# A change to a kernel

A Trainium2 kernel in raw Bass. Each change is traced through the code before it is run; then its result is given, and at the end why.

## The inputs

From the reference program:

~~~python
D_MODEL = 1024
BATCH = 1
SEQ = 512
DEPTH = 2
DEC_BATCH = 8
DEC_SEQ = 1
PAST_LEN = 4096
PAGE_SIZE = 128
N_EVEN = (DEPTH + 1) // 2
N_ODD = DEPTH // 2
EPS = 1e-6
A_HEADS = 4
A_WIDTH = D_MODEL // 2
A_DK = A_WIDTH // A_HEADS
A_DV = A_DK
A_CONV = 4
A_CHUNK = 64
B_HEAD = 64
B_WIDTH = D_MODEL // 2
B_HEADS = B_WIDTH // B_HEAD
B_LORA_W = 64
B_LORA_A = 64
B_LORA_G = 128
B_SHIFT_WIDTH = 3 * B_WIDTH + B_LORA_W + B_LORA_A + B_LORA_G
B_LN_EPS = 64e-5
EVEN_PROJ = 4 * A_WIDTH + 2 * A_HEADS + B_SHIFT_WIDTH
C_DK = 128
C_DV = 128
C_HEADS = D_MODEL // C_DK
C_WIDTH = C_HEADS * C_DK
C_CHUNK = 32
P_HEADS = 8
P_NKEYS = 128
P_NEXPERTS = P_NKEYS * P_NKEYS
P_DKEY = 256
P_TOPK = 16
P_BLOCK = 64
kernel_name = 'hybrid_mlstm_rwkv7_hgrn2_peer_step'
~~~

The reference program's inputs, by name, type and shape:

~~~text
x_prompt: float32 [1, 512, 1024]
x_sample: float32 [8, 1, 1024]
c_prompt: float32 [1, 1024]
c_sample: float32 [8, 1024]
state_mlstm_C: float32 [1, 8, 4, 128, 128]
state_mlstm_n: float32 [1, 8, 4, 128]
state_mlstm_m: float32 [1, 8, 4]
state_mlstm_conv: float32 [1, 8, 3, 1024]
state_rwkv_S: float32 [1, 8, 8, 64, 64]
state_rwkv_shift: float32 [1, 8, 1, 1792]
state_hgrn_S: float32 [1, 8, 8, 128, 128]
norm_mix_g: float32 [2, 1024]
norm_ffn_g: float32 [2, 1024]
norm_final_g: float32 [1024]
ada_w: float32 [2, 1024, 6144]
ada_b: float32 [2, 6144]
even_w_in: float32 [1, 1024, 3848]
even_w_out: float32 [1, 1024, 1024]
mlstm_conv_w: float32 [1, 4, 1024]
mlstm_conv_b: float32 [1, 1024]
mlstm_gate_b: float32 [1, 8]
mlstm_norm_g: float32 [1, 512]
rwkv_mu: float32 [1, 1792]
rwkv_w0: float32 [1, 512]
rwkv_w2: float32 [1, 64, 512]
rwkv_a0: float32 [1, 512]
rwkv_a2: float32 [1, 64, 512]
rwkv_g2: float32 [1, 128, 512]
rwkv_k_k: float32 [1, 512]
rwkv_k_a: float32 [1, 512]
rwkv_r_k: float32 [1, 512]
rwkv_ln_g: float32 [1, 512]
rwkv_ln_b: float32 [1, 512]
odd_w_in: float32 [1, 1024, 4096]
odd_w_out: float32 [1, 1024, 1024]
hgrn_lb_logits: float32 [1, 1024]
hgrn_norm_g: float32 [1, 128]
peer_w_q: float32 [2, 1024, 2048]
peer_keys: float32 [2, 8, 2, 128, 128]
peer_u: float32 [2, 16384, 1024]
peer_v: float32 [2, 16384, 1024]
~~~

## The kernel

This version passes the check below. Parts that the changes do not touch are left out, as marked.

~~~python
from contextlib import ExitStack
import numpy as np
import concourse.bass as bass
from concourse import mybir
from concourse.alu_op_type import AluOpType as ALU
ACT = mybir.ActivationFunctionType
AX = mybir.AxisListType.X
F32 = mybir.dt.float32
F32R = mybir.dt.float32r
U32 = mybir.dt.uint32
P = 128
D = 1024
# ... lines 13 to 32 left out
        self.sem = s.ctx.enter_context(s.nc.semaphore(name))
        self.base = 0
    def at(self, n):
        return self.base + n
    def close(self, n):
        self.base += n
# ... lines 39 to 45 left out
class Arena:
# ... lines 47 to 51 left out
        for i, (at, size) in enumerate(self.free):
# ... lines 53 to 62 left out
        for i, (at, size) in enumerate(self.free):
# ... lines 64 to 68 left out
    def give(self, place):
        self.free = sorted([f for f in self.free if f[1]] + [place])
        merged = []
        for at, n in self.free:
            if merged and merged[-1][0] + merged[-1][1] == at:
                merged[-1] = (merged[-1][0], merged[-1][1] + n)
            else:
                merged.append((at, n))
        self.free = merged
class Buffers:
# ... lines 79 to 84 left out
    def take_parts(self, s, name, *shape):
        used = int(np.prod(shape)) - (NP - N if shape[-1] == NP else 0)
        at, n = self.arena.place(used)
        ap = s.nc.alloc_sbuf_tensor_at(name, [P, *shape], F32R, offset=s.arena_base + 4 * at)[:]
        self.places.append((ap, (at, n)))
        return ap
    def last(self, s, name, *shape):
        (at, size), n = self.arena.free[-1], int(np.prod(shape))
# ... lines 93 to 101 left out
def tiles_stage(s, groups, banks=1, begin=None):
# ... lines 103 to 106 left out
    for _, who, _ in groups:
        count[who] += 1
        place.append(count[who])
# ... lines 110 to 166 left out
        for at, a, z in self.blocks[b]:
# ... lines 168 to 173 left out
        b, at = self.units[i]
# ... lines 175 to 186 left out
    def close(self):
        s = self.s
        s.w_high.close(len(self.units))
        s.w_low.close(len(self.units))
        for r in range(RAW):
            s.weights[r].close(sum(16 * len(pieces) for b, pieces in enumerate(self.blocks) if b % RAW == r))
def split_stage(s, proj, groups, normed, ahead=None, pool_first=None, dve_first=None, dve_later=None, scaled_here=False, drained=None, act_each=None, dve_each=None, dve_lag=0, sp_each=None):
# ... lines 194 to 199 left out
    for i, (unit, _, who, _) in enumerate(groups):
        count[who] += 1
        place.append(count[who])
        if unit is not None:
            assert unit == len(through)
            through.append(i + 1)
# ... lines 206 to 427 left out
        for src, at in pieces:
# ... lines 429 to 445 left out
        at = 0
# ... lines 447 to 452 left out
def load_rows(s, mods):
    nc, io = s.nc, s.io
    rows, xtok = s.rows, s.xtok
    def put(name, src, at=0):
# ... lines 457 to 515 left out
    for k in range(DT):
        groups.append(transposes(s, [(xtok[:, i, k * P:(k + 1) * P], i * P) for i in range(TT)], "dve",
                                 lambda eng, ps, k=k: copy(eng, nc, s.x[:, k, 0:T], ps[:, 0:T])))
    groups.append(transposes(s, [(xtok[0:B, TT, k * P:(k + 1) * P], k * B) for k in range(DT)], "dve",
# ... lines 520 to 600 left out
    def close(self):
        s = self.s
        for sem in (s.mod_made, s.mod_kept, s.mod_turned, s.mod_done):
            sem.close(self.count)
        for slot in range(self.slots):
            s.mod_loaded[slot].close(16 * len(range(slot, self.count, self.slots)))
def mix_norm(s, layer, proj, mods):
    nc = s.nc
    ps, x, h = s.ps, s.x, s.h
# ... lines 610 to 675 left out
    for sem, n in ((s.sq_ready, DT), (s.sq_paired, DT // 2), (s.sum_ready, 1), (s.root_ready, 2), (s.xn_ready, DT), (s.gain_ready, 1),
                   (s.folded, 1)):
# ... lines 678 to 686 left out
class SideMods:
# ... lines 688 to 691 left out
    def make_group(self, j, index):
# ... lines 693 to 702 left out
        self.makes.append(index)
# ... lines 704 to 727 left out
    def close(self):
        for x in range(2):
            self.there[x].close(16 * len(range(x, len(self.makes), 2)))
# ... lines 731 to 763 left out
def even_projection(s, e):
# ... lines 765 to 806 left out
    at = {}
    for unit, (fill, who, drain) in enumerate(big):
        at[unit] = len(groups)
        groups.append((unit, fill, who, drain))
        if 9 <= unit < 13:
            k = unit - 9
            groups.append(turned_tile(s, at[unit - 1], e.stage[:, k % 2, :], e.v, k * P, other(k)))
        for j in range(SIDE_UNITS):
            if make_after[j] == unit - 1:
                groups.append(e.side.turn_group(j))
        for j in range(SIDE_UNITS):
            if make_after[j] == unit:
                groups.append(e.side.make_group(j, len(groups)))
# ... lines 820 to 856 left out
    def between(dve, i):
# ... lines 858 to 862 left out
        if i == chain_at[0]:
            steps.append(gate_chain(s, e, dve))
# ... lines 865 to 883 left out
    ps, rw = s.ps, e.rw
    heads = lambda ap: ap.rearrange("p (h t) -> p h t", h=AH)
    at = lambda h: slice(h * P, (h + 1) * P)
# ... lines 887 to 1134 left out
    for sem in (s.ml_rows, s.ml_counted):
        sem.close(1)
    s.ml_asked.close(TT - 1)
    for sem in (s.ml_sums, s.ml_masked, s.ml_scored, s.ml_exped, s.ml_keyed, s.ml_outer, s.ml_carried, s.ml_read,
                s.ml_inverse, s.ml_spread, s.ml_kept, s.ml_done):
# ... lines 1140 to 1142 left out
    ps = s.ps
# ... lines 1144 to 1246 left out
        for quarter, (to, at) in quarters(s.h, s.x):
# ... lines 1248 to 1301 left out
    ps = s.ps
# ... lines 1303 to 1416 left out
    ps, xb = s.ps, e.xb
# ... lines 1418 to 1572 left out
    ps, xb = s.ps, e.xb
# ... lines 1574 to 1844 left out
    ps, xb = s.ps, e.xb
# ... lines 1846 to 1894 left out
    ps = s.ps
# ... lines 1896 to 1986 left out
    e.sprod = spare[:, 0:1024].rearrange("p (b i x) -> p b i x", b=2, i=2)
    e.sa = spare[:, 1024:1088].rearrange("p (b i a) -> p b i a", b=B, i=2)
    e.dr = spare[:, 1088:1120].rearrange("p (a b) -> p a b", a=4)
    e.brk = spare[:, 1120:1184].rearrange("p (i a b) -> p i a b", i=2, a=4)
    rwkv_samples(s, e)
    e.give(e.S, e.rows)
    e.cum, e.kh = e.take([P, 4, T], [P, 4, T])
    e.bh = s.h[:, 4:8, 0:T]
    e.ke, e.be = e.cum, e.b[:, :, 0:T]
    rwkv_decays(s, e)
    e.give(wmod, mrows)
    e.give(e.kk, e.ld, e.t1, e.t2, e.masks, e.mtmp, e.carry)
    half = [P, 2, 4, 64]
    e.AT, e.Bm, e.tok, e.LV, e.M = e.take([P, 4, 8, 64], [P, 4, 8, 64], [P, 2, 4, 256], half, half)
    e.X, e.M2, e.X2, e.M4, e.X4, e.M8 = e.take(half, half, half, half, half, half)
    e.R, e.R2, e.O1, e.O2, e.L2, e.GU = e.take(half, half, half, half, half, [P, 2, 4, P])
    rwkv_chunks(s, e)
    e.give(e.kt, e.cum, e.kh, e.b, e.tok, e.LV, e.M, e.X, e.M2, e.X2, e.M4, e.X4, e.M8, e.R, e.R2, e.O1, e.O2)
    e.give(e.L2, e.GU)
    e.Z, e.Zout = e.take([P, 4, 9, 64], [64, 8, 64])
    wmod, mrows = e.take([P, 3, DT, MU], [P, 2, MU])
    e.mods = Mods(s, 1, EARLY_MODS, 12, wmod, mrows, bank_pairs(0, 1, 2, 3, 12 - EARLY_MODS))
    rwkv_states(s, e)
    e.give(e.AT, e.Bm, e.Z, e.Zout)
    s.raw = s.bufs.take([P, RAW, DT, MU])
    e.t1, e.t2 = e.take(four, four)
    s.proj = Projection(s, s.io["even_w_out"][0], wide_blocks(0, D))
    rwkv_output(s, e)
    e.give()
HC = 2 * NH
HK = NH * TOPK
GT = 16
GJ = 8
TJ = 2
# ... lines 2021 to 2027 stand in the diff
U_PLACES, V_PLACES = 3, 4
QUADS = TD // 4
TILE_ORDER = (3, 0, 1, 2)
FIRST_QUADS = QUADS - 3 * P // 4
LEAD = 2
GATE_RING = 4
QUAD_RATE = 1.06
SPILL = 2
# ... lines 2036 to 2042 stand in the diff
    if n % TJ == 0:
        dve.wait_ge(q.u_loaded[slot].sem, q.u_loaded[slot].at(128 * (pair // 2 + 1)))
    if n >= 2:
        dve.wait_ge(q.u_high.sem, q.u_high.at(n - 1))
        dve.wait_ge(q.u_ready.sem, q.u_ready.at(n - 1))
    s.nc.vector.transpose(q.uT[:, n % 2].rearrange("p k (b e) -> p k b e", b=4),
                          q.u[:, slot, :, n % TJ, :].rearrange("p b (k i) -> p k b i", i=32)).then_inc(q.turned.sem, 1)
def high_u(s, q, act, n):
    act.wait_ge(q.turned.sem, q.turned.at(n + 1))
    if n >= 3:
        act.wait_ge(q.hidden_sum.sem, q.hidden_sum.at(n - 2))
    s.nc.scalar.copy(q.uTs[:, (n + 1) % 3, 0], q.uT[:, n % 2]).then_inc(q.u_high.sem, 1)
def low_u(s, q, pool, n):
    pool.wait_ge(q.u_high.sem, q.u_high.at(n + 1))
    s.nc.gpsimd.tensor_tensor(q.uTs[:, (n + 1) % 3, 1], q.uT[:, n % 2], q.uTs[:, (n + 1) % 3, 0].bitcast(F32),
                              ALU.subtract).then_inc(q.u_ready.sem, 1)
def load_u(s, q, sp, layer, pair):
    u_dram = s.io["peer_u"][layer].rearrange("(b p a j) (c f) -> a c p b j f", b=4, p=32, j=TJ, c=4)
    slot = pair % 2
    for j in range(TJ):
        for c in range(4):
            sp.dma_start(q.u[32 * c:32 * c + 32, slot, :, j, :], u_dram[pair, c][:, :, j]).then_inc(
                q.u_loaded[slot].sem, 16)
def high_q(s, q, act, i):
    act.wait_ge(q.wq_loaded[(i // 2) % WQ].sem, q.wq_loaded[(i // 2) % WQ].at(64 * (i // 2 // WQ + 1)))
    if i >= 3:
        act.wait_ge(q.asked.sem, q.asked.at(i - 2))
    s.nc.scalar.copy(q.uTs[:, i % 3, 0], q.wq[(i // 2) % WQ][:, :, (i % 2) * P:(i % 2 + 1) * P]).then_inc(q.wq_high.sem, 1)
def low_q(s, q, pool, i):
    pool.wait_ge(q.wq_high.sem, q.wq_high.at(i + 1))
    s.nc.gpsimd.tensor_tensor(
        q.uTs[:, i % 3, 1], q.wq[(i // 2) % WQ][:, :, (i % 2) * P:(i % 2 + 1) * P], q.uTs[:, i % 3, 0].bitcast(F32),
        ALU.subtract).then_inc(q.wq_low.sem, 1)
def load_w(s, q, sp, layer, b):
# ... lines 2077 to 2084 left out
    ps, x, h, hs = s.ps, s.x, s.h, q.hs
# ... lines 2086 to 2287 left out
    for sem, n in ((s.sq_ready, DT), (s.sq_paired, DT - 2), (s.sum_ready, 2), (s.root_ready, 3), (q.xn, 4), (q.h_made, 4), (q.h_side, 1),
                   (s.x_turned, 16 * 16), (q.hs_high, 2 * DT), (q.h_plain, DT - 4), (q.hs_low, DT), (q.keys_loaded, 16 * NH),
                   (q.keys_made, 4), (q.wq_high, HC), (q.wq_low, HC),
                   (q.keys_kept, 4), (q.asked, HC), (q.q_act, HC), (q.q_dve, HC), (q.sc_made, HC), (q.ss_made, 4), (q.ss_kept, 4), (q.hrow_made, 1), (q.hrow_kept, 1)):
# ... lines 2292 to 2328 left out
def peer_hidden(s, q, layer):
    nc = s.nc
    ps = s.ps
# ... lines 2332 to 2341 left out
    small_rows = [f32(q.hot[0:SMALL, i, 2]).rearrange("p t w -> p (t w)") for i in range(2)]
# ... lines 2343 to 2353 left out
    def routing(dve):
        v = nc.vector
        link = lambda ins: s.dve_chain.link(dve, ins)
        def sample_routing():
# ... lines 2358 to 2374 left out
            v.tensor_copy(q.best[0:n, 0], gate[:, 0, 0:1])
            v.tensor_copy(ab[:, 0], posa)
            link(v.tensor_copy(ab[:, 1], pos))
            v.tensor_scalar(gate[:, 0, :], gate[:, 0, :], q.best[0:n, 0, 0:1], None, ALU.subtract).then_inc(q.shifted.sem, 1)
# ... lines 2379 to 2388 left out
        def sample_sums():
# ... lines 2390 to 2394 left out
            link(v.tensor_reduce(q.best[0:n, 0, :], gate[:, 0, :], AX, ALU.add))
            link(v.reciprocal(q.best[0:n, 0], q.best[0:n, 0]))
            v.tensor_scalar(r.gate[:], gate[:, 0, :], q.best[0:n, 0, 0:1], None, ALU.mult).then_inc(q.s_picked.sem, 1)
# ... lines 2398 to 2435 left out
        for t, tile in enumerate(TILE_ORDER):
# ... lines 2437 to 2451 left out
            v.tensor_copy(q.best[:], q.gate[:, :, 0:1])
# ... lines 2453 to 2461 left out
            v.tensor_tensor(q.gate, q.gate, q.best[:].to_broadcast([P, NH, TOPK]),
# ... lines 2463 to 2470 left out
                yield 2.3
                link(v.tensor_tensor(eq4(q.cand[:]), eq4(q.cand[:]), found[:, c].unsqueeze(2).to_broadcast(four), ALU.mult))
                yield 2.3
                if c == 0 and t:
                    dve.wait_ge(q.picks_turned.sem, q.picks_turned.at(t))
                link(v.tensor_reduce(q.picked[:, c, :], q.cand[:].rearrange("p h (k a) -> p (h k) a", a=TOPK),
                                     AX, ALU.add))
                yield 2.3
            dve.wait_ge(q.exped.sem, q.exped.at(t + 1))
            link(v.tensor_reduce(q.best[:, :, 0], q.gate, AX, ALU.add))
            link(v.reciprocal(q.best[:], q.best[:]))
            v.tensor_tensor(q.picked[:, 2, :].rearrange("p (h k) -> p h k", h=NH), q.gate,
                            q.best[:].to_broadcast([P, NH, TOPK]), ALU.mult).then_inc(q.picks.sem, 1)
            pick_unit[t] = now[0]
            yield 1.0
            if t == 0:
                dve.wait_ge(q.picks.sem, q.picks.at(1))
                link(v.tensor_scalar(r.rowf, q.picked[:, 0, :], float(NK), float(layer * NK * NK), ALU.mult, ALU.add))
                for count, first, step in SETS:
                    own = slice(first, first + count)
                    for side in range(P // count):
                        to, of = slice(side * count, (side + 1) * count), slice(side * count, (side + 1) * count)
                        v.tensor_copy(r.tgate[to, step:step + count], q.picked[own, 2, of])
                        ins = v.tensor_tensor(r.rows[to, step:step + count], r.rowf[own, of], q.picked[own, 1, of], ALU.add)
                ins.then_inc(q.t_picked.sem, 1)
                unit["rows"] = now[0]
                yield 1.6
        unit["routed"] = now[0]
        yield from sample_routing()
        while len(settled) < TT:
            yield 0.0
        yield from sample_sums()
    settled = []
    def settle(dve, t):
# ... lines 2505 to 2510 stand in the diff
        dve.wait_ge(q.chosen.sem, q.chosen.at(t + 1))
        settled.append(t)
    def compare(dve, k):
        if k >= GATE_RING:
            dve.wait_ge(q.gates_made.sem, q.gates_made.at(k - GATE_RING + 1))
        eight = [P, 2, 4, P]
        nc.vector.tensor_tensor(f32(q.hot[:, k % GATE_RING, 0:2]), iota.unsqueeze(1).unsqueeze(1).to_broadcast(eight),
                                q.choice[:, 0:2, first_token(k):first_token(k) + 4].unsqueeze(3).to_broadcast(eight),
                                ALU.is_equal).then_inc(q.onehot.sem, 1)
    def gate_place(k):
        first = 4 * (k % 4)
        return gbuf[:, (k // 4) % 2].rearrange("p a t j -> p t a j")[:, first:first + 4]
    def row_dot(dve, j):
# ... lines 2524 to 2530 stand in the diff
    def gelu(act, n):
        act.wait_ge(q.hidden_sum.sem, q.hidden_sum.at(n + 1))
        if n >= 2:
            act.wait_ge(q.hid_stored[n % 2].sem, q.hid_stored[n % 2].at(16 * (n // 2)))
        nc.scalar.activation(q.hid[:, n % 2, :], ps[:, n % 2, 0:TD], ACT.Gelu_apprx_tanh).then_inc(q.gelu_ready.sem, 1)
    def weigh(act, k):
        act.wait_ge(q.onehot.sem, q.onehot.at(k + 1))
        for i in range(4):
            gate = f32(q.hot[:, k % GATE_RING, 1, i, :])
            ins = nc.scalar.mul(gate, gate, q.choice[:, 2, first_token(k) + i:first_token(k) + i + 1])
        ins.then_inc(q.weighed.sem, 1)
    def gates_out(act, k):
        group, part = k // 4, (k // 4) % 2
        if k % 4 == 0 and group >= 2:
            act.wait_ge(q.gates_stored[part].sem, q.gates_stored[part].at(16 * (group // 2)))
        act.wait_ge(q.gates_made.sem, q.gates_made.at(k + 1))
        nc.scalar.copy(gate_place(k), ps[:, 2 + k % 2, :].rearrange("p (t a j) -> p t a j", t=4, j=GJ)).then_inc(
            q.gates_copied.sem, 1)
    with nc.Block() as block:
        @block.vector
        def _(dve):
            s.dve_chain.link(dve, nc.vector.tensor_copy(iota, s.iota[:]))
            work = routing(dve)
            quads, due, dots, dots_due = 0, 0.0, 0, 0.0
            for n in range(NK):
                now[0] = n
                if n >= 2:
                    turn_u(s, q, dve, n)
                credit = UNIT_WORK
                for t in range(TT):
                    if pick_unit.get(t, NK) + 2 == n:
                        settle(dve, t)
                        credit -= 0.6
                due = min(due + QUAD_RATE, 2.0)
                while due >= 1.0 and quads < QUADS and quad_tile(quads) in settled:
                    compare(dve, quads)
                    quad_unit[quads] = n
# ... lines 2568 to 2580 stand in the diff
                while credit > 0:
                    spent = next(work, None)
                    if spent is None:
                        break
                    credit -= spent if spent > 0 else UNIT_WORK
            assert quads == QUADS and dots == GATHER_STEPS and row_unit[GATHER_STEPS - 1] <= DOTS_END
            assert next(work, None) is None
            gate_rows(s, q, dve, 0)
            low_w(s, q, dve, 0)
        for t in range(B):
            sum_unit[t] = unit["sums"] - 1 + t % 2 + 4 * (t // 2)
        @block.gpsimd
        def _(pool):
            for n in range(NK):
                if n >= 2:
                    low_u(s, q, pool, n)
                if n == NK - 1:
                    low_v(s, q, pool, 0)
                for t in range(B):
                    if n == (unit["gather"] + SAMPLE_STEP * t if t < 2 else dot_unit[t - 2] + 1):
                        if t < 2:
                            pool.wait_ge(q.s_turned.sem, q.s_turned.at(32))
                        else:
                            pool.wait_ge(q.s_dotted.sem, q.s_dotted.at(t - 1))
                        pool.indirect_dma_start(
                            out=rows_of[:, t % 2], out_offset=None, in_=u_rows,
                            in_offset=bass.IndirectOffsetOnAxis(ap=r.idxT[:, t:t + 1], axis=0)).then_inc(
                                q.us_loaded[t % 2].sem, 16)
                for t in range(B):
                    if n == (dot_unit[t + 6] + 1 if t < 2 else sum_unit[t - 2] + 3):
                        if t < 2:
                            pool.wait_ge(q.s_dotted.sem, q.s_dotted.at(t + 7))
                        else:
                            pool.wait_ge(q.s_summed.sem, q.s_summed.at(t - 1))
                        pool.indirect_dma_start(
# ... lines 2616 to 2618 left out
                for j in range(GATHER_STEPS):
                    if n == (unit["rows"] + 1 if j < U_PLACES else row_unit[j - U_PLACES] + 1):
                        if j == 0:
                            pool.wait_ge(q.t_picked.sem, q.t_picked.at(1))
                        if j >= U_PLACES:
                            pool.wait_ge(q.t_dotted.sem, q.t_dotted.at(j - U_PLACES + 1))
# ... lines 2625 to 2629 left out
        def _(pe):
            mm = nc.tensor.matmul
            for n in range(NK + LEAD + 1):
                if n == 1:
                    for k in range(DT):
                        for i, (first, last) in enumerate(((TD + SMALL, T), (TD, TD + SMALL))):
# ... lines 2636 to 2638 left out
                    ins.then_inc(q.t_turned.sem, 1)
                if n < NK:
# ... lines 2641 to 2643 left out
                    for k in range(DT):
                        for wp, xp in ((0, 0), (0, 1), (1, 0)):
                            ins = mm(ps[:, n % 2, 0:TD], q.uTs[:, (n + 1) % 3, wp, k, :], q.hs[:, xp, k, 0:TD],
                                     start=k == 0 and (wp, xp) == (0, 0), stop=k == DT - 1 and wp == 1)
                    ins.then_inc(q.hidden_sum.sem, 1)
                for t in range(TT):
                    if pick_unit[t] == n + 1 or (n == 0 and pick_unit[t] < 1):
                        pe.wait_ge(q.picks.sem, q.picks.at(t + 1))
                        if t:
                            pe.wait_ge(q.chosen.sem, q.chosen.at(t))
# ... lines 2654 to 2656 left out
                for t in range(B):
                    if sum_unit[t] == n:
                        if t == 0:
                            pe.wait_ge(q.s_weighted.sem, q.s_weighted.at(1))
                            pe.wait_ge(q.chosen.sem, q.chosen.at(TT))
# ... lines 2662 to 2671 left out
                for k in range(QUADS):
                    if quad_unit[k] == n + 1 or (n == 0 and quad_unit[k] < 1):
                        pe.wait_ge(q.weighed.sem, q.weighed.at(k + 1))
                        if k == 0:
                            pe.wait_ge(q.t_copied.sem, q.t_copied.at(3))
# ... lines 2677 to 2683 left out
        def _(act):
            for n in range(NK + LEAD + 2):
# ... lines 2686 to 2695 left out
                if row_unit[GATHER_STEPS - 1] == n + 1:
                    act.wait_ge(q.t_dotted.sem, q.t_dotted.at(GATHER_STEPS))
                    nc.scalar.activation(q.thid, q.thid, ACT.Gelu_apprx_tanh).then_inc(q.t_gelu.sem, 1)
                if n == 2:
                    act.wait_ge(q.t_turned.sem, q.t_turned.at(1))
                    for i in range(2):
                        ins = nc.scalar.copy(
                            small_rows[i].rearrange("p (a k i) -> p k a i", a=2, i=32),
                            ps[0:SMALL, 4:6, :].rearrange("p g (k a i) -> p (g k) a i", a=4, i=32)[:, :, 2 * i:2 * i + 2])
                    ins.then_inc(q.t_copied.sem, 1)
                    act.wait_ge(q.t_copied.sem, q.t_copied.at(1))
                    for side in range(P // LARGE):
                        part = slice(side * LARGE, (side + 1) * LARGE)
                        nc.scalar.copy(token_rows[part].rearrange("p (a k i) -> p k a i", a=4, i=32),
                                       ps[0:LARGE, 2:4, :].rearrange("p g (k a i) -> p (g k) a i", a=4, i=32)).then_inc(
                                           q.t_copied.sem, 1)
                if row_unit[LARGE - 1] == n:
                    act.wait_ge(q.t_dotted.sem, q.t_dotted.at(LARGE))
                    for side in range(P // SMALL):
                        part = slice(side * SMALL, (side + 1) * SMALL)
                        for i in range(2):
                            ins = nc.scalar.copy(token_rows[part, i * 512:(i + 1) * 512], small_rows[i])
                        ins.then_inc(q.t_copied.sem, 1)
# ... lines 2719 to 2732 left out
        def _(sp):
# ... lines 2734 to 2744 left out
            first_gates = max(unit["flat"], quad_unit[QUADS - 1], row_unit[GATHER_STEPS - 1]) + 3
            assert first_gates < NK - 2 * TJ
            for n in range(NK + 1):
# ... lines 2748 to 2768 left out
                    with nc.allow_non_contiguous_dma("a list of indices turned"):
                        sp.dma_start(r.idxT[:], s.pick_dram.rearrange("t p -> p t")).then_inc(q.s_turned.sem, 16)
                        sp.dma_start(r.gateT[:], s.pgate_dram.rearrange("t p -> p t")).then_inc(q.s_turned.sem, 16)
                for t in range(4):
                    if n == unit["gather"] + SAMPLE_STEP * t - 2:
                        sp.dma_start(xb_of[t], s.hrow_dram[t:t + 1, :].to_broadcast([P, D])).then_inc(q.xb_loaded[t].sem, 16)
                for t in range(4, B):
                    if n == dot_unit[t - 4]:
                        sp.wait_ge(q.s_dotted.sem, q.s_dotted.at(t - 3))
                        sp.dma_start(xb_of[t - 4], s.hrow_dram[t:t + 1, :].to_broadcast([P, D])).then_inc(
                            q.xb_loaded[t - 4].sem, 16)
                if n == first_gates:
                    for i in range(2):
                        sp.wait_ge(q.gates_stored[i].sem, q.gates_stored[i].at(16 * QUADS // 8))
                    sp.wait_ge(q.s_summed.sem, q.s_summed.at(B))
                    sp.wait_ge(q.t_dotted.sem, q.t_dotted.at(GATHER_STEPS))
                    sp.wait_ge(q.s_columns.sem, q.s_columns.at(1))
                    for part in range(2):
                        load_gates(s, q, sp, part)
                if n == NK - 4:
                    sp.wait_ge(q.turned.sem, q.turned.at(NK - TJ))
                    load_v(s, q, sp, layer, 0)
                if n == NK - 2:
                    sp.wait_ge(q.turned.sem, q.turned.at(NK))
                    load_v(s, q, sp, layer, 1)
                    sp.wait_ge(q.u_ready.sem, q.u_ready.at(NK - 1))
                    sp.wait_ge(q.hid_stored[0].sem, q.hid_stored[0].at(16))
                    load_hidden(s, q, sp, 0)
            sp.wait_ge(q.u_ready.sem, q.u_ready.at(NK))
            for n in range(1, 4):
                sp.wait_ge(q.hid_stored[n % 2].sem, q.hid_stored[n % 2].at(16 * (n // 2 + 1)))
                load_hidden(s, q, sp, n)
            for i in range(2):
                sp.wait_ge(q.hid_stored[i].sem, q.hid_stored[i].at(16 * NK // 2))
# ... lines 2803 to 2809 stand in the diff
                   (q.s_columns, 1)):
        sem.close(n)
    q.sc_loaded[0].close(16)
    q.hrow_stored.close(16)
    for i in range(4):
        q.xb_loaded[i].close(32)
    for i in range(2):
        q.us_loaded[i].close(64)
        q.vs_loaded[i].close(64)
    for i in range(U_PLACES):
        q.gu_loaded[i].close(16 * len(range(i, GATHER_STEPS, U_PLACES)))
    for i in range(2):
        q.ss_stored[i].close(32)
        q.u_loaded[i].close(128 * NK // TJ // 2)
        q.hid_stored[i].close(16 * NK // 2)
        q.gates_stored[i].close(16 * QUADS // 8)
def load_gates(s, q, sp, group):
    part = group % 2
    sp.dma_start(q.g[:, part], s.gate_dram[group]).then_inc(q.g_loaded[part].sem, 16)
def load_v(s, q, sp, layer, pair):
    v_dram = s.io["peer_v"][layer].rearrange("(i a j) d -> a i j d", a=NK // TJ, j=TJ)
    slot = pair % 3
    sp.dma_start(q.v[slot], v_dram[pair]).then_inc(q.v_loaded[slot].sem, 16)
def load_hidden(s, q, sp, n):
    sp.dma_start(q.hid_in[:, n % 4, 0:TD], s.hid_dram[n]).then_inc(q.hid_loaded[n % 4].sem, 16)
def high_v(s, q, act, n):
    slot = (n // TJ) % 3
    if n % TJ == 0:
        act.wait_ge(q.v_loaded[slot].sem, q.v_loaded[slot].at(16 * (n // (3 * TJ) + 1)))
    if n >= 3:
        act.wait_ge(q.out_sum.sem, q.out_sum.at(n - 2))
    s.nc.scalar.copy(q.vs[n % 3][:, 0], q.v[slot][:, n % TJ, :]).then_inc(q.v_high.sem, 1)
def low_v(s, q, eng, n):
    slot = (n // TJ) % 3
    eng.wait_ge(q.v_high.sem, q.v_high.at(n + 1))
    eng.tensor_tensor(q.vs[n % 3][:, 1], q.v[slot][:, n % TJ, :], q.vs[n % 3][:, 0].bitcast(F32),
                              ALU.subtract).then_inc(q.v_ready.sem, 1)
def gate_rows(s, q, dve, n):
    part = (n // GJ) % 2
    dve.wait_ge(q.hid_loaded[n % 4].sem, q.hid_loaded[n % 4].at(16 * (n // 4 + 1)))
    if n % GJ == 0:
        dve.wait_ge(q.g_loaded[part].sem, q.g_loaded[part].at(16 * (n // (2 * GJ) + 1)))
    if n >= 2:
        dve.wait_ge(q.w_ready.sem, q.w_ready.at(n - 1))
    s.nc.vector.tensor_tensor(q.w[n % 2], q.hid_in[:, n % 4, 0:TD], q.g[:, part, :, n % GJ], ALU.mult).then_inc(q.gated.sem, 1)
def high_w(s, q, act, n):
    act.wait_ge(q.gated.sem, q.gated.at(n + 1))
    s.nc.scalar.copy(q.ws[n % 3][:, 0, 0:TD], q.w[n % 2]).then_inc(q.w_high.sem, 1)
def low_w(s, q, eng, n):
    eng.wait_ge(q.w_high.sem, q.w_high.at(n + 1))
    eng.tensor_tensor(q.ws[n % 3][:, 1, 0:TD], q.w[n % 2], q.ws[n % 3][:, 0, 0:TD].bitcast(F32),
                              ALU.subtract).then_inc(q.w_ready.sem, 1)
def take_row(s, q, pool, layer, j):
    rows = s.io["peer_v"].rearrange("l e d -> (l e) d")
    if j >= V_PLACES:
        pool.wait_ge(q.t_summed.sem, q.t_summed.at(j - V_PLACES + 1))
    pool.indirect_dma_start(
        out=q.v_place[:, j % V_PLACES], out_offset=None, in_=rows,
        in_offset=bass.IndirectOffsetOnAxis(ap=q.rs.rows[:, j:j + 1], axis=0)).then_inc(q.gv_loaded[j % V_PLACES].sem, 16)
def add_row(s, q, dve, j):
    dve.wait_ge(q.gv_loaded[j % V_PLACES].sem, q.gv_loaded[j % V_PLACES].at(16 * (j // V_PLACES + 1)))
    weight = q.tweight[:, j:j + 1]
    total = q.row_sums[:, 0 if j < LARGE else 1]
    if j in (0, LARGE):
        s.nc.vector.tensor_scalar(total, q.v_place[:, j % V_PLACES], weight, None, ALU.mult).then_inc(q.t_summed.sem, 1)
        return
    dve.wait_ge(q.t_summed.sem, q.t_summed.at(j))
# ... lines 2877 to 2883 stand in the diff
def state_loads(layer, j):
    return sum(32 if layer or i < B else 64 for i in range(j % 4, j + 1, 4))
def state_stores(layer, j):
    return sum(16 if layer or i < B else 32 for i in range(j % 4, j + 1, 4))
def load_state(s, q, sp, layer, j):
    place, there = state_place(s, j), q.st_loaded[j % 4].sem
    if j >= 4:
        sp.wait_ge(q.st_stored[j % 4].sem, q.st_stored[j % 4].at(state_stores(layer, j - 4)))
    if layer:
        b, g = j // 2, j % 2
        sp.dma_start(place[:, 0:512].rearrange("p (h v) -> p h v", h=4),
                     s.io["state_hgrn_S"][0, b, 4 * g:4 * g + 4].rearrange("h k v -> k h v")).then_inc(there, 16)
        sp.dma_start(place[:, 512:1024], s.vrow_dram[b:b + 1, 512 * g:512 * g + 512].to_broadcast([P, 512])).then_inc(there, 16)
        return
    if j < B:
        sp.dma_start(place[:, 0:512].rearrange("p (h v) -> p h v", h=AH),
                     s.io["state_mlstm_C"][0, j].rearrange("h k v -> k h v")).then_inc(there, 16)
        sp.dma_start(place[:, 512:1024], s.vrow_dram[j:j + 1, 0:512].to_broadcast([P, 512])).then_inc(there, 16)
        return
    b = j - B
    for side in range(2):
        half = place[64 * side:64 * side + 64]
        sp.dma_start(half[:, 0:256].rearrange("v (a k) -> v a k", a=4),
                     s.io["state_rwkv_S"][0, b].rearrange("(a e) v k -> e v a k", e=2)[side]).then_inc(there, 16)
        sp.dma_start(half[:, 256:1024].rearrange("v (i k) -> v i k", k=64),
                     s.rrow_dram[b:b + 1, :, side, :].to_broadcast([64, 12, 64])).then_inc(there, 16)
def update_state(s, q, dve, layer, j):
    v, place = s.nc.vector, state_place(s, j)
    link = lambda ins: s.dve_chain.link(dve, ins)
    kept, kept2 = (s.cols[:, 2, 64 * i:64 * i + 64].rearrange("p (i x) -> p i x", i=2) for i in range(2))
    dve.wait_ge(q.st_loaded[j % 4].sem, q.st_loaded[j % 4].at(state_loads(layer, j)))
    if layer or j < B:
        S, values = (place[:, 512 * i:512 * i + 512].rearrange("p (h v) -> p h v", h=AH) for i in range(2))
        if layer:
# ... lines 2918 to 2931 left out
    at = lambda a: slice(a * B + j - B, a * B + j - B + 1)
# ... lines 2933 to 2954 left out
def peer_outputs(s, q, layer):
    nc = s.nc
    ps = s.ps
    add_unit = [ROW_FIRST + j * ROW_STEP // 100 for j in range(GATHER_STEPS)]
    assert add_unit[-1] < NK - 4
    with nc.Block() as block:
# ... lines 2961 to 2981 left out
        def _(act):
            for n in range(1, NK):
                high_v(s, q, act, n)
                high_w(s, q, act, n)
            for j in range(STATES - 4, STATES):
                act.wait_ge(q.st_stored[j % 4].sem, q.st_stored[j % 4].at(state_stores(layer, j)))
            if layer < LAYERS - 1:
                for k in range(DT):
                    act.wait_ge(s.xn_ready.sem, s.xn_ready.at(k + 1))
                    nc.scalar.activation(s.h[:, k, :], s.x[:, k, :], ACT.Square).then_inc(s.sq_ready.sem, 1)
        @block.gpsimd
        def _(pool):
            for j in range(V_PLACES):
                take_row(s, q, pool, layer, j)
            if layer < LAYERS - 1:
                nc.gpsimd.memset(s.rs2[:], 0.0)
            for n in range(1, NK):
                low_w(s, q, pool, n)
                for j in range(V_PLACES, GATHER_STEPS):
                    if n == add_unit[j - V_PLACES] + 1:
                        take_row(s, q, pool, layer, j)
            if layer < LAYERS - 1:
                for k in range(0, DT - 2, 2):
                    pool.wait_ge(s.sq_ready.sem, s.sq_ready.at(k + 2))
                    nc.gpsimd.tensor_tensor(s.h[:, k, :], s.h[:, k, :], s.h[:, k + 1, :], ALU.add)
        @block.vector
        def _(dve):
            for n in range(1, NK):
                gate_rows(s, q, dve, n)
                low_v(s, q, dve, n)
                for j in range(STATES):
                    if n == STATE_FIRST + STATE_STEP * j + 1:
                        update_state(s, q, dve, layer, j)
                for j in range(GATHER_STEPS):
# ... lines 3016 to 3024 stand in the diff
                nc.vector.scalar_tensor_tensor(s.x[:, k, 0:T], ps[:, k, :], gate[:, k, 0:1], s.x[:, k, 0:T],
                                               ALU.mult, ALU.add).then_inc(s.xn_ready.sem, 1)
            if layer < LAYERS - 1:
                k = DT - 2
                dve.wait_ge(s.sq_ready.sem, s.sq_ready.at(DT))
                nc.vector.tensor_tensor(s.h[:, k, :], s.h[:, k, :], s.h[:, k + 1, :], ALU.add)
        @block.tensor
        def _(pe):
            for n in range(NK):
                pe.wait_ge(q.v_ready.sem, q.v_ready.at(n + 1))
                pe.wait_ge(q.w_ready.sem, q.w_ready.at(n + 1))
                for o in range(DT):
                    for vp, wp in ((0, 0), (0, 1), (1, 0)):
                        ins = nc.tensor.matmul(ps[:, o, 0:TD], q.vs[n % 3][:, vp, o * P:(o + 1) * P], q.ws[n % 3][:, wp, 0:TD],
# ... lines 3039 to 3046 stand in the diff
                    if n == NK - 1 or o == DT - 1:
                        ins.then_inc(q.out_sum.sem, 1)
# ... lines 3049 to 3055 stand in the diff
    for j in range(STATES - 4, STATES):
        q.st_loaded[j % 4].close(state_loads(layer, j))
        q.st_stored[j % 4].close(state_stores(layer, j))
    s.xn_ready.close(DT)
    if layer < LAYERS - 1:
        s.sq_ready.close(DT)
    for i in range(2):
        q.g_loaded[i].close(16 * NK // GJ // 2)
    for i in range(3):
        q.v_loaded[i].close(16 * len(range(i, NK // TJ, 3)))
    for i in range(4):
        q.hid_loaded[i].close(16 * NK // 4)
def peer(s, layer):
    q = s.peer
    s.close_arena()
    with ExitStack() as both:
        gates = s.sb(f"gates{layer}", [P, 2, T * GJ], both)
        q.g = gates[:, :, 0:TD * GJ].rearrange("p a (t j) -> p a t j", j=GJ)
        r = q.rs = State()
        r.rows = s.sb(f"row_index{layer}", [P, GATHER_STEPS], both, U32)
        r.tgate, thid = s.sb(f"row_gates{layer}", [P, GATHER_STEPS], both), s.sb(f"row_hidden{layer}", [P, GATHER_STEPS], both)
        q.thid = q.tweight = thid[:]
        q.u, q.uT = s.sb(f"u_rows{layer}", [P, 2, 4, TJ, 256], both), s.sb(f"u_turned{layer}", [P, 2, DT, P], both)
        q.region, flat = gates[:, 0], gates[:, 1]
        q.scores = q.region[:, 0:2048].rearrange("p (r t k) -> p r t k", r=4, t=TT)
        q.top = q.region[:, 2048:3072].rearrange("p (t a k) -> p t a k", t=TT, a=HC)
        q.topi = q.region[:, 3072:4096].rearrange("p (t a k) -> p t a k", t=TT, a=HC).bitcast(U32)
        with ExitStack() as home:
            q.hot = s.sb(f"onehots{layer}", [P, GATE_RING, 3, 4, P], home, F32R)
        with ExitStack() as home:
            hots = s.sb(f"w_q_first{layer}", [P, GATE_RING * 12 * P], home)[:]
        q.vs = [s.sb(f"first_v{layer}", [P, 2, D], both, F32R)[:]]
        q.ws = [s.sb(f"first_w{layer}", [P, 2, T], both, F32R)[:]]
        q.w = [s.sb(f"first_rows{layer}", [P, GATE_RING * 12 * P - 2 * D - 2 * T], both)[:, 0:TD]]
        with ExitStack() as own:
            q.hs = s.sb(f"h_parts{layer}", [P, 2, DT, NP], own, F32R)
            q.uTs = s.sb(f"u_parts{layer}", [P, 3, 2, DT, P], own, F32R)
            with ExitStack() as first:
                whole = lambda name, shape: s.sb(f"{name}{layer}", shape, first)
                q.sq = gates[:, 0, 0:N]
                q.keys = q.uT[:].rearrange("p a k e -> p (a k) e")
                q.keysT = flat[:, 0:HC * P].rearrange("p (a k) -> p a k", a=HC)
                q.qT = flat[:, 2048:2048 + 2 * N].rearrange("p (a t) -> p a t", a=2)
                q.wq = [q.first_w] + [hots[:, 2048 * i:2048 * i + 2048].rearrange("p (k c) -> p k c", k=DT) for i in range(WQ - 1)]
                q.ranks = flat[:, 3088:3088 + TT * P].rearrange("p (t k) -> p t k", t=TT)
                q.ssc, q.hrow = whole("s_scores_out", [B, 2, 512]), q.uT[0:B, 0].rearrange("b k e -> b (k e)")
                peer_start(s, q, layer)
            whole = lambda name, shape: s.sb(f"{name}{layer}", shape, own)
            q.hid = whole("hidden", [P, 2, TD])
            q.cand = flat[:, 0:2048].rearrange("p (h c) -> p h c", h=NH)
            q.work = flat[:, 2048:4096].rearrange("p (h c) -> p h c", h=8)
            q.hid_in = q.uT[:].rearrange("p a k e -> p (a k e)").rearrange("p (n t) -> p n t", n=4)
            third = lambda slot: q.u[:, slot].rearrange("p b j f -> p (b j f)").rearrange("p (j d) -> p j d", j=TJ)
            q.v = [third(0), third(1), None]
            q.choice = whole("choice", [P, 4, TD])
            spare = s.rstd[:, 0:4 * HK].rearrange("p (a h k) -> p a h k", a=4, h=NH)
            q.gate, q.ab, pos = spare[:, 0], spare[:, 1:3], spare[:, 3]
            posa, q.best, q.picked = whole("posa", [P, NH, TOPK]), whole("best", [P, NH, 1]), whole("picked", [P, 3, HK])
            q.pos, q.posa = pos.bitcast(U32), posa[:].bitcast(U32)
            n = B * NH
            r.rowf, r.scores = q.work[:, 7, 0:HK], whole("s_scores", [n, 2 * P])
            r.picked, r.gate, r.idx = (whole("s_picked", [n, 2, TOPK]), whole("s_gate", [n, TOPK]),
                                       s.sb(f"s_idx{layer}", [n, TOPK], own, U32))
            r.idxT, r.gateT = s.sb(f"s_idxT{layer}", [P, B], own, U32), whole("s_gateT", [P, B])
            r.hid, r.hidm = whole("s_hid", [P, B]), whole("s_hidm", [P, B * B])
            q.gbuf = s.h[:].rearrange("p a b -> p (a b)")[:, 0:2 * NG * GT * GJ]
            peer_hidden(s, q, layer)
        with ExitStack() as own:
            whole = lambda name, shape: s.sb(f"{name}{layer}", shape, own)
            vs, ws = s.sb(f"v_parts{layer}", [P, 2, 2, D], own, F32R), s.sb(f"w_parts{layer}", [P, 2, 2, T], own, F32R)
            q.vs, q.ws = q.vs + [vs[:, i] for i in range(2)], q.ws + [ws[:, i] for i in range(2)]
# ... lines 3127 to 3133 stand in the diff
LEVELS = (64, 32, 16, 8, 4, 2, 1)
def odd_projection(s, o):
    nc = s.nc
    groups = []
    def silu_into(dst):
        def drain(eng, ps):
            nc.scalar.activation(dst[:, 0:256], ps[:, 0, 0:256], ACT.Silu)
            return nc.scalar.activation(dst[:, 256:N], ps[:, 1, 0:264], ACT.Silu)
        return drain
    for k in range(8):
        groups.append((k, None, "act", silu_into(o.q[:, k, :])))
    for k in range(8):
        groups.append((8 + k, None, "dve", to_columns(s, o.k[:, k, :])))
    for k in range(8):
        groups.append((16 + k, None, "dve", to_columns(s, o.stage[:, k % 2, :])))
        if k:
            groups.append(turned_tile(s, len(groups) - (2 if k == 1 else 3), o.stage[:, (k - 1) % 2, :], o.v, (k - 1) * P, "dve"))
    groups.append((24, None, "act", silu_into(o.g[:, 0, :])))
    groups.append(turned_tile(s, len(groups) - 3, o.stage[:, 1, :], o.v, 7 * P, "dve"))
    for k in range(1, 8):
        groups.append((24 + k, None, "act", silu_into(o.g[:, k, :])))
    def cleared(pool):
        nc.gpsimd.memset(o.v[:, TT, :], 0.0).then_inc(s.zeroed.sem, 1)
        block_masks(s, pool, o.bd, [2 * n for n in LEVELS[1:]])
    def masked(dve):
        dve.wait_ge(s.zeroed.sem, s.zeroed.at(1))
        hgrn_masks(s, o, dve)
    def ahead(sp):
        for i in range(2):
            s.proj.free(sp, i)
            o.mods.load(sp, i)
    split_stage(s, s.proj, groups, True, ahead, cleared, dve_later=masked, scaled_here=True)
    s.block_made.close(len(LEVELS) - 1)
    s.zeroed.close(1)
def hgrn_gates(s, o):
    nc = s.nc
    ps = s.ps
# ... lines 3171 to 3281 left out
    ps = s.ps
# ... lines 3283 to 3478 left out
    ps, x = s.ps, s.x
# ... lines 3480 to 3611 left out
def build(nc, io, out):
    with ExitStack() as ctx:
# ... lines 3614 to 3667 left out
        s.ps = ctx.enter_context(nc.psum_tensor("ps", [P, 8, 512], F32))
# ... lines 3669 to 3699 left out
        s.gate_dram = nc.dram_tensor("gate_matrices", [NG, P, TD, GJ], F32).ap()
        s.hid_dram = nc.dram_tensor("hidden_tiles", [NK, P, TD], F32).ap()
# ... lines 3702 to 3729 left out
        q.chosen = Signal(s, "chosen")
# ... lines 3731 to 3755 left out
        q.t_picked, q.t_turned, q.t_copied = s.ml_read, s.ml_inverse, s.ml_spread
        q.t_dotted, q.t_gelu, q.t_summed = s.ml_done, s.block_made, s.side_grown
# ... lines 3758 to 3803 left out
~~~

## The check

Each version is built for the chip and then run in the instruction-level simulator with its race detector on. The run must end, and the outputs must be finite and agree with the reference within bounds. A version can fail by a data race, a semaphore race, a deadlock, NaN or inf, wrong values, a read of memory that it has not written, or a refusal by the build. The simulator fills memory that was never written with NaN and refuses most reads of bytes that still belong to an earlier tile.

## Change 1, to the kernel above

~~~diff
--- before.py
+++ after.py
@@ -2021,7 +2021,7 @@
 LIKELY = 4 * TOPK + (TOPK - 4) * 4
 NG = NK // GJ
 NEG = -3.0e38
-LARGE, SMALL = 64, 32
+LARGE, SMALL = 64, 64
 TD = T - LARGE - SMALL
 SETS = ((LARGE, P - LARGE, 0), (SMALL, P - LARGE - SMALL, LARGE))
 GATHER_STEPS = LARGE + SMALL
@@ -2036,7 +2036,7 @@
 UNIT_WORK = 4.1
 SAMPLE_STEP = 2
 DOTS_END = 117
-DOT_RATE = 1.0
+DOT_RATE = 1.3
 WQ = 4
 def turn_u(s, q, dve, n):
     slot, pair = (n // TJ) % 2, n // TJ
@@ -2505,6 +2505,10 @@
         v = nc.vector
         dve.wait_ge(q.picks_turned.sem, q.picks_turned.at(t + 1))
         n = P - LARGE - SMALL if t == 0 else P
+        if n == 0:
+            v.tensor_copy(q.best[:, 0, :], ps[:, 6, 0:1]).then_inc(q.chosen.sem, 1)
+            settled.append(t)
+            return
         part = slice(TILE_ORDER[t] * P, TILE_ORDER[t] * P + n)
         v.tensor_copy(q.choice[:, 0:2, part], ps[:, 6, 0:2 * P].rearrange("p (i t) -> p i t", i=2)[:, :, 0:n])
         v.tensor_copy(q.choice[:, 2, part], ps[:, 6, 2 * P:2 * P + n]).then_inc(q.chosen.sem, 1)
@@ -2524,7 +2528,7 @@
         if j == 0:
             dve.wait_ge(q.t_copied.sem, q.t_copied.at(3))
         if j == LARGE:
-            dve.wait_ge(q.t_copied.sem, q.t_copied.at(7))
+            dve.wait_ge(q.t_copied.sem, q.t_copied.at(5))
         dve.wait_ge(q.gu_loaded[j % U_PLACES].sem, q.gu_loaded[j % U_PLACES].at(16 * (j // U_PLACES + 1)))
         nc.vector.tensor_tensor_reduce(u_place[j % U_PLACES], u_place[j % U_PLACES], token_rows, 1.0, 0.0, ALU.mult, ALU.add,
                                        q.thid[:, j:j + 1]).then_inc(q.t_dotted.sem, 1)
@@ -2568,13 +2572,13 @@
                     quads, due, credit = quads + 1, due - 1.0, credit - 1.25
                 if n >= unit.get("rows", NK) + 4:
                     dots_due += DOT_RATE
-                    if GATHER_STEPS - dots >= DOTS_END - n:
-                        dots_due = max(dots_due, 1.0)
+                    if GATHER_STEPS - dots >= 2 * (DOTS_END - n):
+                        dots_due = max(dots_due, 2.0)
                     while dots_due >= 1.0 and dots < GATHER_STEPS and (dots != LARGE or n >= row_unit[LARGE - 1] + 4):
                         row_dot(dve, dots)
                         row_unit[dots] = n
                         dots, dots_due, credit = dots + 1, dots_due - 1.0, credit - 1.25
-                    dots_due = min(dots_due, 1.0)
+                    dots_due = min(dots_due, 2.0)
                 if n == row_unit.get(GATHER_STEPS - 1, NK) + 4:
                     dve.wait_ge(q.t_gelu.sem, q.t_gelu.at(1))
                     nc.vector.tensor_tensor(q.tweight, q.thid, r.tgate[:], ALU.mult)
@@ -2803,7 +2807,7 @@
     assert quad_unit[QUADS - 1] < NK - 6
     for sem, n in ((q.turned, NK), (q.u_high, NK), (q.u_ready, NK), (q.hidden_sum, NK), (q.gelu_ready, NK),
                    (q.onehot, QUADS), (q.weighed, QUADS), (q.gates_made, QUADS), (q.gates_copied, QUADS),
-                   (q.t_picked, 1), (q.t_turned, 1), (q.t_copied, 7), (q.t_dotted, GATHER_STEPS), (q.t_gelu, 1),
+                   (q.t_picked, 1), (q.t_turned, 1), (q.t_copied, 5), (q.t_dotted, GATHER_STEPS), (q.t_gelu, 1),
                    (q.sc_act, HC), (q.ranked, HC), (q.picks, TT), (q.picks_turned, TT),
                    (q.chosen, TT), (q.shifted, TT + 1), (q.exped, TT + 1), (q.routed, TT + 1), (q.s_picked, 1), (q.s_stored, 32),
                    (q.s_turned, 32), (q.s_dotted, B), (q.s_gelu, 1), (q.s_weighted, 1), (q.s_summed, B), (q.s_flat, 1),
@@ -2877,7 +2881,7 @@
     s.nc.vector.scalar_tensor_tensor(total, q.v_place[:, j % V_PLACES], weight, total, ALU.mult,
                                      ALU.add).then_inc(q.t_summed.sem, 1)
 STATES, STATE_STEP, STATE_FIRST = 16, 7, 6
-ROW_FIRST, ROW_STEP = 3, 126
+ROW_FIRST, ROW_STEP = 3, 94
 def state_place(s, j):
     flat = s.h[:].rearrange("p k t -> p (k t)")
     return flat[:, 1024 * (j % 4):1024 * (j % 4) + 1024]
@@ -3016,9 +3020,6 @@
                     if n == add_unit[j]:
                         add_row(s, q, dve, j)
             nc.vector.tensor_tensor(q.two_sides, s.ident[:, 0:LARGE], s.ident[:, LARGE:P], ALU.add).then_inc(q.t_summed.sem, 1)
-            dve.wait_ge(q.t_summed.sem, q.t_summed.at(GATHER_STEPS + 1))
-            nc.vector.tensor_tensor(q.four_sides, q.two_sides[:, 0:SMALL], q.two_sides[:, SMALL:LARGE], ALU.add).then_inc(
-                q.t_summed.sem, 1)
             gate = mod_part(s, 5)
             for k in range(DT):
                 dve.wait_ge(q.out_sum.sem, q.out_sum.at(NK + k))
@@ -3039,8 +3040,8 @@
                                                start=n == 0 and (vp, wp) == (0, 0), stop=n == NK - 1 and vp == 1)
                     if n == NK - 1:
                         if o == 0:
-                            pe.wait_ge(q.t_summed.sem, q.t_summed.at(GATHER_STEPS + 2))
-                        nc.tensor.matmul(ps[:, o, TD:TD + SMALL], q.row_sums[:, 1, o * P:(o + 1) * P], q.four_sides,
+                            pe.wait_ge(q.t_summed.sem, q.t_summed.at(GATHER_STEPS + 1))
+                        nc.tensor.matmul(ps[:, o, TD:TD + SMALL], q.row_sums[:, 1, o * P:(o + 1) * P], q.two_sides,
                                          start=True, stop=True)
                         ins = nc.tensor.matmul(ps[:, o, TD + SMALL:T], q.row_sums[:, 0, o * P:(o + 1) * P], q.two_sides,
                                                start=True, stop=True)
@@ -3049,7 +3050,7 @@
     for sem in (q.v_high, q.v_ready, q.gated, q.w_high, q.w_ready):
         sem.close(NK)
     q.out_sum.close(NK - 1 + DT)
-    q.t_summed.close(GATHER_STEPS + 2)
+    q.t_summed.close(GATHER_STEPS + 1)
     for i in range(V_PLACES):
         q.gv_loaded[i].close(16 * len(range(i, GATHER_STEPS, V_PLACES)))
     q.st_done.close(STATES)
@@ -3127,7 +3128,7 @@
             q.v[2], w = whole("v_rows", [P, TJ, D])[:], whole("w_rows", [P, T])
             q.w = q.w + [w[:, 0:TD]]
             v_place, row_sums = whole("row_places", [P, V_PLACES, D]), whole("row_sums", [P, 2, D])
-            q.two_sides, q.four_sides = whole("two_sides", [P, LARGE])[:], whole("four_sides", [P, SMALL])[:]
+            q.two_sides = whole("two_sides", [P, LARGE])[:]
             q.v_place, q.row_sums = v_place[:], row_sums[:]
             peer_outputs(s, q, layer)
     s.open_arena()
~~~

### Trace

1. The diff in order.
- `SMALL` 32 to 64. Derived: `TD` 416 to 384, `SETS` = ((64, 64, 0), (64, 0, 64)), `GATHER_STEPS` 96 to 128, `QUADS` 104 to 96, `FIRST_QUADS` 8 to 0.
- `DOT_RATE` 1.0 to 1.3.
- `settle`: with n == 0, a copy from `ps[:, 6, 0:1]` into `q.best[:, 0, :]` increments `chosen`, then returns early.
- `row_dot`: the wait at `j == LARGE` is 5, not 7.
- The dot pacing allows two per unit.
- `t_copied` closes at 5.
- `ROW_STEP` 126 to 94.
- `four_sides` and its wait go; the PE waits for `GATHER_STEPS + 1` and uses `two_sides`; `t_summed` closes at 129.
- The `four_sides` allocation goes.

2. `t_copied` count. At n == 2 ACT increments once after the `small_rows` copies, then once for each of `P // LARGE` = 2 sides: 3. At `row_unit[LARGE - 1] == n` it loops over `P // SMALL` = 2 sides: 5. The `row_dot` wait is 3 at j = 0 and 5 at j = 64, and the close is 5. `small_rows[i]` is now 64 partitions of the same `hot` bytes, written from `ps[0:64, 4:6]` before they are read, under `t_copied.at(1)`. Destinations start at partitions 0 and 64. The second set overwrites `token_rows` only after `t_dotted.at(64)`. Closed.

3. Which tokens does each set carry? Set one: `own` = 64:128, columns 0 to 63. Set two: `own` = 0:64, columns 64 to 127. Sides 0 and 1 give `to` = 0:64 and 64:128, with picks of the same ranges, so all 128 picks of a token lie on two partitions. The PE turns (448, 512) and (384, 448), 64 columns each, matching the `LARGE` and `SMALL` copies. `r.rows`, `r.tgate` and `thid` are 128 columns wide and all 128 are written. Both inputs of the add, `r.rowf[own, of]` and `q.picked[own, 1, of]`, start on the same partition.

4. The stub in `settle(0)`. Operands are [128, 1] from PSUM and [128, 1] in SBUF, fp32 both, legal for VectorE. Bank 6 was filled by the picks turn, and `picks_turned.at(1)` is waited first. The PE waits `chosen.at(1)` before turning t = 1, so the increment is needed and the bank read is ordered. TT increments remain for the close.

5. Can the stub spoil a live `q.best`? Tile 0's last use is the multiply that increments `picks`, at `pick_unit[0]`. The stub comes at `pick_unit[0] + 2`, while the generator works on tile 1. Tile 1 writes `q.best[:]` from `gate[:, :, 0:1]` after lines 2437 to 2451, which are left out, and reads it in the subtract after 2453 to 2461. Harm would follow if the stub fell between those two, or between the later `tensor_reduce` into `q.best` and the multiply that increments `picks`. About two units of 4.1 credits, less 1.0 and 1.6, precede the stub, and a tile must rank candidates of eight heads before it has a top value; the printed part of one tile after the maximum alone costs about 14. The stub probably lands ahead of the write. The early return also drops `dve.wait_ge(q.chosen...)`, but nothing reads the stub's value, and later linked instructions of the same queue finish after it; the Trainium skill calls VectorE's queue strict FIFO. The exact place rests on left-out lines.

6. Tile 0 now gives no quads. `settled` = [0], with `FIRST_QUADS` = 0, so quads should begin with tile 1. `quad_tile` and `first_token` are left out; with zero quads in the first tile the counting should start at token 0. 96 quads make 24 groups, 12 per part, and 16 * 96 // 8 = 192 = 16 * 12. This agrees with both the `gates_stored` waits and the close.

7. Dot pacing. At 1.3 per unit the pattern is 1, 1, 1, 2. Take a unit n with x+2 and x+3 after x at n-2: the gather of x+3 is issued by GPSIMD at n-1, behind `t_dotted`. With two double units in a row the gather of j is issued at GPSIMD unit n for a dot at DVE unit n. Does that close a ring? `low_u(n)` needs `high_u(n)`, which needs `turn_u(n)`, first in the DVE unit, before the dots. No ring arises unless ACT is already blocked on that dot. ACT blocks on the last dot at its iteration n where `row_unit[127] == n + 1`. Should `row_unit[124]` be n, GPSIMD would need `high_u(n+1)`, whose place in ACT's loop is left out. This needs 2, 2 at the end, hence the forced branch `GATHER_STEPS - dots >= 2 * (DOTS_END - n)`. From a start near 14, 1.3 per unit finishes 128 dots near 115, with few remaining against 2 * (117 - n), so the branch probably does not fire. A residual doubt, not a found fault.

8. The end bound: with force, two dots a unit up to 117 always suffices, so `row_unit[127] <= DOTS_END` holds. The extra dots take 40 credits of DVE pacing and eight fewer quads return 10. Whether routing still settles every tile soon enough for `quad_unit[QUADS - 1] < NK - 6` and `first_gates < 124` depends on unseen costs.

9. `add_unit`: j = 127 gives 3 + 119 = 122 < 124. j = 16 and 17 share unit 18. Gap from j-4 to j is at least 3, so `take_row(j)` at `add_unit[j-4] + 1` precedes the DVE wait by at least two units. It waits `t_summed.at(j - 3)`, the add that last read the place. j = 0 and j = 64 begin the two totals; every other add waits `t_summed.at(j)`, so two in one unit are ordered.

10. Final sums. 128 adds plus `two_sides` give 129, the PE's wait and the close. Columns 384 to 447 take `row_sums[:, 1]`, columns 448 to 511 take `row_sums[:, 0]`, both folded by a [128, 64] pair of identities: p and p + 64 add, as in step 3. The starts come after the bank's main group has ended; the Trainium skill's PSUM page says `first_mm` clears bits, not data, so the 384 columns stay.

11. Space. Three row buffers grow by 128 bytes each, 384 in all; `four_sides` leaves 128, `hid` and `choice` shrink by 768. The first peer stage and the output stage grow slightly. The total cannot be formed.

12. Weighing. All counts, token ranges and folds agree. The riskiest new access is the write to `q.best[:, 0, :]`; it lands between tile 0's last read and tile 1's rewrite, with the `picks_turned.at(1)` wait covering the PSUM side. Remaining doubts are the builder's pacing assertions and the tail of the dots. The forecast is a pass.

Verdict before the run: it passes the check (chance of passing: 69 in 100).

### Result

The version passed the check.

## Why change 1 passed

A near version deadlocked:

~~~text
DeadlockException: Deadlock detected!
simulate(): machine quiescent with 6 timeline(s) still parked — deadlock:
  Core 0: DVE waits for ACT, ACT waits for DVE.
  Core 0: DVE is stuck at I-10516 (EventSemaphore, just before kernel.py:2533): ml_spread (Sem151) is 9 and must be >= 11. ACT I-37329 (TensorCopy, kernel.py:2706) would add 1, but comes 1353 instructions after I-16561, where ACT is stuck; 52 more instructions would add to it.
[cut]
~~~

From that version to this one:

~~~diff
--- before.py
+++ after.py
@@ -2529,5 +2529,5 @@
             dve.wait_ge(q.t_copied.sem, q.t_copied.at(3))
         if j == LARGE:
-            dve.wait_ge(q.t_copied.sem, q.t_copied.at(7))
+            dve.wait_ge(q.t_copied.sem, q.t_copied.at(5))
         dve.wait_ge(q.gu_loaded[j % U_PLACES].sem, q.gu_loaded[j % U_PLACES].at(16 * (j // U_PLACES + 1)))
         nc.vector.tensor_tensor_reduce(u_place[j % U_PLACES], u_place[j % U_PLACES], token_rows, 1.0, 0.0, ALU.mult, ALU.add,
@@ -2808,5 +2808,5 @@
     for sem, n in ((q.turned, NK), (q.u_high, NK), (q.u_ready, NK), (q.hidden_sum, NK), (q.gelu_ready, NK),
                    (q.onehot, QUADS), (q.weighed, QUADS), (q.gates_made, QUADS), (q.gates_copied, QUADS),
-                   (q.t_picked, 1), (q.t_turned, 1), (q.t_copied, 7), (q.t_dotted, GATHER_STEPS), (q.t_gelu, 1),
+                   (q.t_picked, 1), (q.t_turned, 1), (q.t_copied, 5), (q.t_dotted, GATHER_STEPS), (q.t_gelu, 1),
                    (q.sc_act, HC), (q.ranked, HC), (q.picks, TT), (q.picks_turned, TT),
                    (q.chosen, TT), (q.shifted, TT + 1), (q.exped, TT + 1), (q.routed, TT + 1), (q.s_picked, 1), (q.s_stored, 32),
~~~

`t_copied` is one count read at fixed numbers, and its number of increments follows `P // SMALL`. ACT adds 1 after the `small_rows` copies, 2 from `for side in range(P // LARGE)`, then one per trip of `for side in range(P // SMALL)`. With `SMALL` = 32 that made 3 + 4 = 7, which protected the kernel before the change. With `SMALL` = 64 it makes 3 + 2 = 5. The wait `q.t_copied.at(5)` at `j == LARGE` and the close `(q.t_copied, 5)` both match.

The near version kept 7 in both places. Its message fits: ml_spread, the semaphore behind `t_copied`, "is 9 and must be >= 11". With a base of 4 these are 4 + 5 and 4 + 7. The next increment, ACT I-37329, comes 1353 instructions after I-16561, where ACT is stuck, so ACT cannot reach it. The message says ACT waits for DVE; the exact wait is cut, likely one on `turned`, since DVE stands before dot 64 and turns no further rows. The close at 7 would also have put the next base 2 too high; not run by itself.

The deciding rule comes from the code: a wait can be met only if its increments are issued before the waiter is needed again. The message confirms it.

On a chip. No chip run of this version is shown, and a pass in the simulator leaves that open.

The trace in hindsight. The forecast was right. Step 2 decided it: 3, then 5, matching wait and close. Three side claims are false. Step 1, "allows two per unit": `dots_due` is capped at 2.0 only after the loop, so after the pause at `LARGE` the next unit starts from 2.0 + 1.3 = 3.3 and issues three dots. Step 7, "the pattern is 1, 1, 1, 2": adding 1.3 gives 1, 1, 1, 2, 1, 1, 2, 1, 1, 2, that is 13 dots in ten units. Step 8, "always suffices": `(dots != LARGE or n >= row_unit[LARGE - 1] + 4)` stops dots for three units, and a late start would fail too. Steps 5, 6, 7 and 8 rested on left-out lines or guesses (the stub's place, `quad_tile`, a start near 14), and step 11 formed no total. The pass settles for these inputs in the simulator the stub's place, the pacing assertions, the tail of the dots and the space.

To carry over. When a constant sets the trip count of a loop that increments a semaphore, recount the increments and compare the total with every literal wait and close on that semaphore.
